# A change to a kernel

A Trainium2 kernel in Tile. Each change is traced through the code before it is run; then its result is given, and at the end why.

## The inputs

From the reference program:

~~~python
D_MODEL = 1024
BATCH = 1
SEQ = 512
DEPTH = 2
N_META = 16
S5_GROUP = 16
S5_GROUPS = D_MODEL // S5_GROUP
S5_STATE = 64
N_HEADS = 16
HEAD_DIM = D_MODEL // N_HEADS
D_FF = ((8 * D_MODEL + 3 * 256 - 1) // (3 * 256)) * 256
Q_BLOCK = 128
N_A_LAYERS = DEPTH // 2
N_B_LAYERS = DEPTH - N_A_LAYERS
RMS_EPS = 1e-6
DT_MIN = 1e-3
DT_MAX = 1e-1
kernel_name = "s5_yoco_stickbreaking_hybrid"
_drawn_inputs = setup_inputs
def setup_inputs(seed: int = 0) -> dict:
    key = jax.random.key(seed)
    ks = jax.random.split(key, 24)
    f32 = jnp.float32
    G, P, C = S5_GROUPS, S5_STATE, S5_GROUP
    HD = N_HEADS * HEAD_DIM
    x = jax.random.normal(ks[0], (BATCH, SEQ, D_MODEL), f32)
    meta_tokens = jax.random.normal(ks[1], (N_META, D_MODEL), f32)
    norm_mix = 1.0 + 0.02 * jax.random.normal(ks[2], (DEPTH, D_MODEL), f32)
    norm_ffn = 1.0 + 0.02 * jax.random.normal(ks[3], (DEPTH, D_MODEL), f32)
    n_idx = jnp.arange(P, dtype=f32)
    s5_a_re = -0.5 + 0.01 * jax.random.normal(ks[4], (N_A_LAYERS, G, P), f32)
    s5_a_im = math.pi * n_idx + 0.01 * jax.random.normal(ks[5], (N_A_LAYERS, G, P), f32)
    s5_log_dt = jax.random.uniform(ks[6], (N_A_LAYERS, G), f32, math.log(DT_MIN), math.log(DT_MAX))
    s5_b_re = jax.random.normal(ks[7], (N_A_LAYERS, G, P, C), f32) * (2 * C) ** -0.5
    s5_b_im = jax.random.normal(ks[8], (N_A_LAYERS, G, P, C), f32) * (2 * C) ** -0.5
    s5_c_re = jax.random.normal(ks[9], (N_A_LAYERS, G, C, P), f32) * P ** -0.5
    s5_c_im = jax.random.normal(ks[10], (N_A_LAYERS, G, C, P), f32) * P ** -0.5
    s5_d = jax.random.normal(ks[11], (N_A_LAYERS, D_MODEL), f32)
    s5_w_glu = jax.random.normal(ks[12], (N_A_LAYERS, D_MODEL, 2 * D_MODEL), f32) * D_MODEL ** -0.5
    norm_kv = 1.0 + 0.02 * jax.random.normal(ks[13], (D_MODEL,), f32)
    w_kv = jax.random.normal(ks[14], (D_MODEL, 2 * HD), f32) * D_MODEL ** -0.5
    w_q = jax.random.normal(ks[15], (N_B_LAYERS, D_MODEL, HD), f32) * D_MODEL ** -0.5
    w_o = jax.random.normal(ks[16], (N_B_LAYERS, HD, D_MODEL), f32) * HD ** -0.5
    w_ffn_in = jax.random.normal(ks[17], (DEPTH, D_MODEL, 2 * D_FF), f32) * D_MODEL ** -0.5
    w_ffn_out = jax.random.normal(ks[18], (DEPTH, D_FF, D_MODEL), f32) * D_FF ** -0.5
    norm_final = 1.0 + 0.02 * jax.random.normal(ks[19], (D_MODEL,), f32)
    return {"x": x, "meta_tokens": meta_tokens, "norm_mix": norm_mix, "norm_ffn": norm_ffn,
            "s5_a_re": s5_a_re, "s5_a_im": s5_a_im, "s5_log_dt": s5_log_dt,
            "s5_b_re": s5_b_re, "s5_b_im": s5_b_im, "s5_c_re": s5_c_re, "s5_c_im": s5_c_im,
            "s5_d": s5_d, "s5_w_glu": s5_w_glu, "norm_kv": norm_kv, "w_kv": w_kv,
            "w_q": w_q, "w_o": w_o, "w_ffn_in": w_ffn_in, "w_ffn_out": w_ffn_out,
            "norm_final": norm_final}
def setup_inputs(seed=0):
    import zlib
    import numpy as np
    out = dict(_drawn_inputs(seed))
    spreads = {}
    factors = {'norm_mix': 5.137,
     'norm_ffn': 2.989,
     's5_a_re': 8.0,
     'norm_kv': 4.878,
     'norm_final': 2.846}
    for name, (base, spread) in spreads.items():
        noise = np.random.default_rng([zlib.crc32(name.encode()), seed]).standard_normal(out[name].shape)
        drawn = base * np.exp(spread * noise) if base else spread * noise
        out[name] = __import__('jax').numpy.asarray(drawn.astype(out[name].dtype))
    for name, factor in factors.items():
        out[name] = (out[name] * factor).astype(out[name].dtype)
    return out
~~~

## The kernel

This version passes the check below. Parts that the changes do not touch are left out, as marked.

~~~python
import math
from contextlib import ExitStack
import numpy as np
import concourse.bass as bass
import concourse.tile as tile
from concourse import mybir
from concourse._compat import with_exitstack
F32 = mybir.dt.float32
F32R = mybir.dt.float32r
BF16 = mybir.dt.bfloat16
I32 = mybir.dt.int32
ACTF = mybir.ActivationFunctionType
ALU = mybir.AluOpType
PSUM = bass.MemoryType.PSUM
DRAM = bass.MemoryType.DRAM
D = 1024
KD = D // 128
NTOK = 528
NREAL = 512
T = 8
NCH = NTOK // T
NG = 64
NPAIR = NG // 2
NST = 64
CH = 16
NH = 16
AHEAD = 2
PADW = (T - 1) * CH
N1F = 8
N1K = 4
HD = 64
DFF = 2816
KF = DFF // 128
EPS = 1e-6
MAGIC = 12582912.0
G_MIX0, G_FFN0, G_KV, G_MIX1, G_FFN1, G_FIN, G_D = range(7)
OFF = {0: 0, 1: 128, 2: 256, 3: 384}
@with_exitstack
def trunk_kernel(ctx, tc, xu, xn, prm, octp, gvec, c_id, c_rev, c_i16, c_blk, c_mask,
                 w_glu, w_in0, w_out0, w_kv, w_q, w_o, w_in1, w_out1, out):
    nc = tc.nc
    pe, dve, act, pool, sp = nc.tensor, nc.vector, nc.scalar, nc.gpsimd, nc.sync
    base = ctx.enter_context(tc.tile_pool(name="base", bufs=1))
    raw_p = ctx.enter_context(tc.tile_pool(name="wraw", bufs=3))
    wh_p = ctx.enter_context(tc.tile_pool(name="wh", bufs=3))
    wl_p = ctx.enter_context(tc.tile_pool(name="wl", bufs=3))
    rs_p = ctx.enter_context(tc.tile_pool(name="rs", bufs=1))
    x_p = ctx.enter_context(tc.tile_pool(name="xs", bufs=1))
    dram = ctx.enter_context(tc.tile_pool(name="dram", bufs=1, space=DRAM))
    h = [base.tile([128, NTOK], F32, tag=f"h{k}", name=f"h{k}") for k in range(KD)]
    gv = base.tile([128, 7, KD], F32, tag="gv", name="gv")
    ident = base.tile([128, 128], F32, tag="ident", name="ident")
    ones = base.tile([128, 128], F32, tag="ones", name="ones")
    epsc = base.tile([128, 1], F32, tag="epsc", name="epsc")
    steps = []
    def add_w(src, n, kt):
        for f in range(n):
            k0 = 0
            while k0 < kt:
                nk = min(8, kt - k0)
                steps.append((src, f, k0, nk))
                k0 += nk
# ... lines 63 to 77 left out
    def w_load(n):
        while state["load"] <= min(n, len(steps) - 1):
            i = state["load"]
            src, f, k0, nk = steps[i]
            r = raw_p.tile([128, 8, 128], F32, tag="raw", name=f"raw{i}")
            sp.dma_start(out=r[:, 0:nk, :], in_=src[f, :, k0 * 128:(k0 + nk) * 128].rearrange("p (k m) -> p k m", m=128))
            raws[i] = r
            state["load"] += 1
    def w_split(n):
        while state["split"] <= min(n, len(steps) - 1):
            i = state["split"]
            w_load(i + 2)
            src, f, k0, nk = steps[i]
            r = raws.pop(i)[:, 0:nk, :]
            wh = wh_p.tile([128, 8, 128], F32R, tag="wh", name=f"wh{i}")
            wl = wl_p.tile([128, 8, 128], F32R, tag="wl", name=f"wl{i}")
            act.activation(out=wh[:, 0:nk, :], in_=r, func=ACTF.Copy)
            dve.tensor_tensor(out=wl[:, 0:nk, :], in0=r, in1=wh[:, 0:nk, :], op=ALU.subtract)
            splits[i] = (wh, wl)
            state["split"] += 1
    def w_next():
        i = state["use"]
        w_split(i + AHEAD)
        state["use"] += 1
        return splits.pop(i), steps[i][3], steps[i][2]
    def mm_steps(ps, xh, xl, cols, first=True, last=True):
        (wh, wl), nk, k0 = w_next()
        for k in range(nk):
            kk = k0 + k
            for j, (w, x) in enumerate(((wh, xh), (wh, xl), (wl, xh))):
                for (pc, c0, n) in cols:
                    pe.matmul(ps[pc][:, 0:n], lhsT=w[:, k, :], rhs=x[kk][:, c0:c0 + n],
                              start=(first and k == 0 and j == 0), stop=(last and k == nk - 1 and j == 2))
            yield
    def mm_tile(ps, xh, xl, cols, first=True, last=True):
        for _ in mm_steps([ps[:, 0], ps[:, 1]], xh, xl, cols, first, last):
            pass
    COLS_A = [(0, 0, 264), (1, 264, 264)]
    def x_tiles(tag, n):
        a = [x_p.tile([128, n], F32R, tag=f"{tag}h{k}", name=f"{tag}h{k}") for k in range(KD)]
        b = [x_p.tile([128, n], F32R, tag=f"{tag}l{k}", name=f"{tag}l{k}") for k in range(KD)]
        return a, b
    def split_x(k, xh, xl, n, gain):
        if gain is None:
            act.activation(out=xh[k], in_=h[k][:, 0:n], func=ACTF.Copy)
            dve.tensor_tensor(out=xl[k], in0=h[k][:, 0:n], in1=xh[k], op=ALU.subtract)
        else:
            g = gv[:, gain, k:k + 1]
            act.activation(out=xh[k], in_=h[k][:, 0:n], func=ACTF.Copy, scale=g)
            dve.scalar_tensor_tensor(out=xl[k], in0=h[k][:, 0:n], scalar=g, in1=xh[k], op0=ALU.mult, op1=ALU.subtract)
    def ssq_add(k, ssq, n, eng=None):
        e = eng or pool
        if k == 0:
            e.tensor_tensor(out=ssq, in0=h[k][:, 0:n], in1=h[k][:, 0:n], op=ALU.mult)
        else:
            sq = rs_p.tile([128, NTOK], F32, tag="sq", name="sq")
            e.tensor_tensor(out=sq[:, 0:n], in0=h[k][:, 0:n], in1=h[k][:, 0:n], op=ALU.mult)
            e.tensor_tensor(out=ssq, in0=ssq, in1=sq[:, 0:n], op=ALU.add)
    def new_ssq(n):
        t = rs_p.tile([128, NTOK], F32, tag="ssq", name="ssq")
        return t[:, 0:n]
    def make_rstd(ps, ssq, n, tmp):
        m = n // 2
        r = rs_p.tile([128, NTOK], F32, tag="rstd", name="rstd")
        v, t = tmp
        for j in range(2):
            pe.matmul(ps[j][:, 0:m], lhsT=ones, rhs=ssq[:, j * m:(j + 1) * m], start=True, stop=True)
        for j in range(2):
            dve.tensor_scalar(out=v[:, j * m:(j + 1) * m], in0=ps[j][:, 0:m], scalar1=1.0 / D, scalar2=EPS, op0=ALU.mult, op1=ALU.add)
# ... lines 147 to 153 left out
        dve.tensor_tensor(out=rn, in0=rn, in1=t, op=ALU.mult)
        return r
    sp.dma_start(out=gv, in_=gvec)
    dve.memset(ones, 1.0)
    dve.memset(epsc, EPS)
    act.preload_act_table_set("trig_and_small")
    with ExitStack() as s5x:
        s5 = s5x.enter_context(tc.tile_pool(name="s5", bufs=1))
        psum = s5x.enter_context(tc.tile_pool(name="psA", bufs=3, space=PSUM))
        pstg = s5x.enter_context(tc.tile_pool(name="psS", bufs=1, space=PSUM))
        def bank2(name):
            return psum.tile([128, 2, 512], F32, tag="b2", name=name)
        def bank1(name):
            return pstg.tile([128, 512], F32, tag=name, name=name)
        ct = s5.tile([128, NPAIR, NCH], F32, tag="ct", name="ct")
        st = s5.tile([128, NPAIR, NCH], F32, tag="st", name="st")
        pr = s5.tile([128, 2, T + 1, NPAIR], F32, tag="pr", name="pr")
        y1 = s5.tile([128, T + 1, NPAIR, 2], F32, tag="y1", name="y1")
        y2 = s5.tile([128, T + 1, NPAIR, 2], F32, tag="y2", name="y2")
        m8 = s5.tile([128, NPAIR], F32, tag="m8", name="m8")
        rsu = s5.tile([128, NCH], F32, tag="rsu", name="rsu")
        dg = s5.tile([128, KD], F32, tag="dg", name="dg")
        i16 = s5.tile([128, CH], F32, tag="i16", name="i16")
        phc = [s5.tile([128, NCH, 8], I32, tag=f"part{j}", name=f"phc{j}") for j in range(4)]
        pha = s5.tile([128, NCH, 8], F32, tag="part4", name="pha")
        hpi = s5.tile([128, 1], F32, tag="hpi", name="hpi")
        rev = s5.tile([NCH, NCH], F32, tag="rev", name="rev")
        io1 = s5x.enter_context(tc.tile_pool(name="io1", bufs=1))
        io2 = s5x.enter_context(tc.tile_pool(name="io2", bufs=2))
        opd, uu, ett_, oo, stg, vps, ysbs, decs, es = {}, {}, {}, {}, {}, {}, {}, {}, {}
        def loads(o):
            p = io2.tile([128, 704], F32, tag="op", name="op")
            sp.dma_start(out=p, in_=octp[o])
            opd[o], uu[o] = p, h[o].rearrange("p (g c) -> p g c", g=8)
        def pb(o, comp):
            return pr[:, comp, 1:T, 4 * o:4 * o + 4].rearrange("p s a -> p a s").unsqueeze(3).to_broadcast([128, 4, T - 1, CH])
        def e_stage(o):
            p = opd[o]
            sb_, sc_ = bank1("sb"), bank1("sc")
            b_ = sb_[:, 0:128].rearrange("p (e q c) -> p e q c", e=2, q=4)
            dve.tensor_tensor(out=b_, in0=p[:, 0:128].rearrange("p (e q c) -> p e q c", e=2, q=4),
                              in1=p[:, 128:192].rearrange("p (q c) -> p q c", q=4).unsqueeze(1).to_broadcast([128, 2, 4, CH]), op=ALU.mult)
            act.activation(out=sc_[:, 0:256], in_=p[:, 192:448], func=ACTF.Copy)
            stg[o] = sc_
            et = io1.tile([128, 2, 4, T, CH], F32, tag="e", name="e")
            es[o] = et
            n = T - 1
            def vb(e):
                return b_[:, e].unsqueeze(2).to_broadcast([128, 4, n, CH])
            ta = io1.tile([128, 4, n, CH], F32, tag="ta", name="ta")
            tb = io1.tile([128, 4, n, CH], F32, tag="tb", name="tb")
            dve.tensor_tensor(out=et[:, 0, :, 1:], in0=vb(0), in1=pb(o, 0), op=ALU.mult)
            yield
            dve.tensor_tensor(out=ta, in0=vb(1), in1=pb(o, 1), op=ALU.mult)
            pool.tensor_tensor(out=et[:, 0, :, 1:], in0=et[:, 0, :, 1:], in1=ta, op=ALU.subtract)
            yield
            dve.tensor_tensor(out=et[:, 1, :, 1:], in0=vb(0), in1=pb(o, 1), op=ALU.mult)
            yield
            dve.tensor_tensor(out=tb, in0=vb(1), in1=pb(o, 0), op=ALU.mult)
            pool.tensor_tensor(out=et[:, 1, :, 1:], in0=et[:, 1, :, 1:], in1=tb, op=ALU.add)
            act.activation(out=et[:, :, :, 0, :], in_=b_, func=ACTF.Copy)
            yield
        def e_trans(o):
            et = es.pop(o)
            ep = bank2("ep")
            for e in range(2):
                for q in range(4):
                    pe.transpose(ep[:, e, 128 * q:128 * q + 128], et[:, e, q].rearrange("p s c -> p (s c)"), ident)
            ett = io1.tile([128, 2, 4, 128], F32, tag="et", name="et")
            for e in range(2):
                act.activation(out=ett[:, e], in_=ep[:, e].rearrange("p (q m) -> p q m", q=4), func=ACTF.Copy)
            ett_[o] = ett
        def v_mm(o):
            ett, u = ett_.pop(o), uu[o]
            vp = bank2("vp")
            for e in range(2):
                for g in range(8):
                    q, g2 = divmod(g, 2)
                    pe.matmul(vp[64 * g2:64 * g2 + 64, e, q * NCH:(q + 1) * NCH], lhsT=ett[:, e, q, 64 * g2:64 * g2 + 64],
                              rhs=u[:, g, :], start=True, stop=True)
            vps[o] = vp
        def u_stage(o):
            pool.tensor_tensor(out=uu[o], in0=uu[o], in1=rsu.unsqueeze(1).to_broadcast([128, 8, NCH]), op=ALU.mult)
            dec = io2.tile([128, 4, NCH], F32, tag="dec", name="dec")
            act.activation(out=dec, in_=m8[:, 4 * o:4 * o + 4].unsqueeze(2).to_broadcast([128, 4, NCH]), func=ACTF.Copy)
            pool.memset(dec[:, :, 0:1], 0.0)
            decs[o] = dec
        def drain(g):
            for _ in g:
                pass
        with tc.tile_pool(name="init", bufs=1) as ini:
            def sm(tag, shape=(128, NPAIR), dt=F32):
                return ini.tile(list(shape), dt, tag=tag, name=tag)
            pm = sm("pm", (128, 3, NPAIR))
            act.dma_start(out=pm, in_=prm)
            blk = sm("blk", (128, 128))
            act.dma_start(out=blk, in_=c_blk)
            for j in range(KD):
                sp.dma_start(out=h[j], in_=xu[:, 8 * j:8 * j + 8, :].rearrange("p g c -> p (g c)"))
                if j == 3:
                    loads(0)
            act.dma_start(out=ident, in_=c_id)
            act.dma_start(out=rev, in_=c_rev)
            act.dma_start(out=i16, in_=c_i16)
            rps = bank1("sb")
            sqs = []
            def square(j):
                sq = ini.tile([128, 8, NCH], F32, tag=f"sq{j}", name="sq")
                act.activation(out=sq, in_=h[j].rearrange("p (g c) -> p g c", g=8), func=ACTF.Square)
                sqs.append(sq)
            def fold(j):
                sr = ini.tile([128, NCH], F32, tag=f"sr{j}", name="sr")
                dve.tensor_reduce(out=sr, in_=sqs[j].rearrange("p g c -> p c g"), axis=mybir.AxisListType.X, op=ALU.add)
                pe.matmul(rps[:, 0:NCH], lhsT=blk, rhs=sr, start=(j == 0), stop=(j == KD - 1))
            are, aim, ldt = pm[:, 0, :], pm[:, 1, :], pm[:, 2, :]
            def exp_poly(dst, x, tg):
                t = sm(f"{tg}t")
                n = sm(f"{tg}n")
                p = sm(f"{tg}p")
                dve.tensor_scalar(out=x, in0=x, scalar1=-87.0, scalar2=88.0, op0=ALU.max, op1=ALU.min)
                dve.tensor_scalar(out=t, in0=x, scalar1=1.4426950408889634, scalar2=MAGIC + 127.0, op0=ALU.mult, op1=ALU.add)
                dve.tensor_scalar(out=n, in0=t, scalar1=MAGIC + 127.0, scalar2=None, op0=ALU.subtract)
                dve.scalar_tensor_tensor(out=x, in0=n, scalar=-0.693359375, in1=x, op0=ALU.mult, op1=ALU.add)
                dve.scalar_tensor_tensor(out=x, in0=n, scalar=2.12194440e-4, in1=x, op0=ALU.mult, op1=ALU.add)
                dve.tensor_scalar(out=t.bitcast(I32), in0=t.bitcast(I32), scalar1=23, scalar2=None, op0=ALU.logical_shift_left)
                dve.tensor_scalar(out=p, in0=x, scalar1=1.0 / 5040, scalar2=None, op0=ALU.mult)
                for c in (1.0 / 720, 1.0 / 120, 1.0 / 24, 1.0 / 6, 0.5, 1.0):
                    dve.scalar_tensor_tensor(out=p, in0=p, scalar=c, in1=x, op0=ALU.add, op1=ALU.mult)
                dve.scalar_tensor_tensor(out=dst, in0=p, scalar=1.0, in1=t, op0=ALU.add, op1=ALU.mult)
            dt = sm("dt")
            ang = sm("ang")
            kq = sm("kq")
            ph = sm("ph", (128, T + 1, NPAIR), I32)
            mg = sm("mg", (128, T + 1, NPAIR))
            xa = sm("xa")
            pool.memset(ph[:, 0, :], 0)
            for j in range(4):
# ... lines 291 to 296 left out
            dve.tensor_scalar(out=kq, in0=ang, scalar1=0.15915494309189535, scalar2=MAGIC, op0=ALU.mult, op1=ALU.add)
            dve.tensor_scalar(out=kq, in0=kq, scalar1=MAGIC, scalar2=None, op0=ALU.subtract)
            for c in (-6.28125, -0.0019350051879882812, -3.0199159819e-07):
                dve.scalar_tensor_tensor(out=ang, in0=kq, scalar=c, in1=ang, op0=ALU.mult, op1=ALU.add)
            dve.tensor_scalar(out=ang, in0=ang, scalar1=4294967296.0 / (2 * math.pi), scalar2=2147483520.0, op0=ALU.mult, op1=ALU.min)
            dve.tensor_scalar(out=ph[:, 1, :], in0=ang, scalar1=-2147483520.0, scalar2=None, op0=ALU.max)
            sc = float(np.nextafter(np.float32(2 * math.pi / 4294967296.0), np.float32(0)))
            cs = sm("cs", (128, T + 1, NPAIR))
            sn = sm("sn", (128, T + 1, NPAIR))
            def sincos():
                act.activation(out=sn, in_=ph, func=ACTF.Sin, scale=sc)
                act.activation(out=cs, in_=ph, func=ACTF.Abs)
                act.activation(out=cs, in_=cs, func=ACTF.Sin, scale=-sc, bias=hpi)
            def int_powers(p, cnt):
                w = p.shape[2]
                n = 2
                while n < cnt:
                    m = min(n, cnt - n)
                    pool.tensor_tensor(out=p[:, n, :], in0=p[:, n // 2, :], in1=p[:, n // 2, :], op=ALU.add)
                    if m > 1:
                        pool.tensor_tensor(out=p[:, n + 1:n + m, :], in0=p[:, 1:m, :],
                                           in1=p[:, n:n + 1, :].to_broadcast([128, m - 1, w]), op=ALU.add)
                    n += m
            for j in range(KD):
                square(j)
            int_powers(ph, T + 1)
            for j in range(4):
                pool.tensor_copy(phc[j][:, 1, :], ph[:, T, 8 * j:8 * j + 8])
                int_powers(phc[j], NCH)
            exp_poly(mg[:, 1, :], xa, "eb")
            sincos()
            n = 2
            while n <= T:
                m = n // 2
                dve.tensor_tensor(out=mg[:, m + 1:n + 1, :], in0=mg[:, 1:m + 1, :],
                                  in1=mg[:, m:m + 1, :].to_broadcast([128, m, NPAIR]), op=ALU.mult)
                n *= 2
            den = sm("den")
            t0 = sm("t0")
            fr = sm("fr")
            fi = sm("fi")
            am1 = sm("am1")
            dve.tensor_tensor(out=den, in0=are, in1=are, op=ALU.mult)
            dve.tensor_tensor(out=t0, in0=aim, in1=aim, op=ALU.mult)
            dve.tensor_tensor(out=den, in0=den, in1=t0, op=ALU.add)
            dve.reciprocal(out=den, in_=den)
            dve.tensor_tensor(out=pr[:, 0], in0=mg, in1=cs, op=ALU.mult)
            dve.tensor_tensor(out=pr[:, 1], in0=mg, in1=sn, op=ALU.mult)
            dve.tensor_copy(m8, mg[:, T, :])
            def tables(j):
                a = slice(8 * j, 8 * j + 8)
                act.activation(out=pha, in_=phc[j], func=ACTF.Abs)
                act.activation(out=ct[:, a], in_=pha.rearrange("p c a -> p a c"), func=ACTF.Sin, scale=-sc, bias=hpi)
                act.activation(out=st[:, a], in_=phc[j].rearrange("p c a -> p a c"), func=ACTF.Sin, scale=sc)
            def tables(j):
                a = slice(8 * j, 8 * j + 8)
                act.activation(out=pha, in_=phc[j], func=ACTF.Abs)
                act.activation(out=ct[:, a], in_=pha.rearrange("p c a -> p a c"), func=ACTF.Sin, scale=-sc, bias=hpi)
                act.activation(out=st[:, a], in_=phc[j].rearrange("p c a -> p a c"), func=ACTF.Sin, scale=sc)
            def rs_chain():
                for j in range(KD):
                    fold(j)
                    yield
                vv = sm("vv", (128, NCH))
                tt = sm("tt", (128, NCH))
                dve.tensor_scalar(out=vv, in0=rps[:, 0:NCH], scalar1=1.0 / D, scalar2=EPS, op0=ALU.mult, op1=ALU.add)
                yield
                dve.tensor_scalar(out=tt.bitcast(I32), in0=vv.bitcast(I32), scalar1=1, scalar2=None, op0=ALU.logical_shift_right)
                yield
                dve.tensor_scalar(out=rsu.bitcast(I32), in0=tt.bitcast(I32), scalar1=-1.0, scalar2=float(0x5F3759DF), op0=ALU.mult, op1=ALU.add)
                yield
                for _ in range(3):
                    dve.tensor_tensor(out=tt, in0=rsu, in1=rsu, op=ALU.mult)
                    yield
                    dve.scalar_tensor_tensor(out=tt, in0=tt, scalar=-0.5, in1=vv, op0=ALU.mult, op1=ALU.mult)
                    yield
                    dve.scalar_tensor_tensor(out=rsu, in0=tt, scalar=1.5, in1=rsu, op0=ALU.add, op1=ALU.mult)
                    yield
            def f_chain():
                dve.tensor_scalar(out=am1, in0=pr[:, 0, 1, :], scalar1=1.0, scalar2=None, op0=ALU.subtract)
                a_i = pr[:, 1, 1, :]
                yield
                dve.tensor_tensor(out=fr, in0=am1, in1=are, op=ALU.mult)
                dve.tensor_tensor(out=t0, in0=a_i, in1=aim, op=ALU.mult)
                yield
                dve.tensor_tensor(out=fr, in0=fr, in1=t0, op=ALU.add)
                dve.tensor_tensor(out=fi, in0=a_i, in1=are, op=ALU.mult)
                yield
                dve.tensor_tensor(out=fr, in0=fr, in1=den, op=ALU.mult)
                dve.tensor_tensor(out=t0, in0=am1, in1=aim, op=ALU.mult)
                yield
                dve.tensor_tensor(out=fi, in0=fi, in1=t0, op=ALU.subtract)
                yield
                dve.tensor_tensor(out=fi, in0=fi, in1=den, op=ALU.mult)
                yield
            def weave(*gens):
                gens = list(gens)
                while gens:
                    gens = [g for g in gens if next(g, 0) is None]
            weave(e_stage(0), rs_chain(), f_chain())
            e_trans(0)
            def fb(x):
                return x.unsqueeze(1).to_broadcast([128, T + 1, NPAIR])
            qr = sm("qr", (128, T + 1, NPAIR))
            qi = sm("qi", (128, T + 1, NPAIR))
            qt = sm("qt", (128, T + 1, NPAIR))
            dve.tensor_tensor(out=qr, in0=pr[:, 0], in1=fb(fr), op=ALU.mult)
            dve.tensor_tensor(out=qt, in0=pr[:, 1], in1=fb(fi), op=ALU.mult)
            dve.tensor_tensor(out=qr, in0=qr, in1=qt, op=ALU.subtract)
            dve.tensor_tensor(out=qi, in0=pr[:, 0], in1=fb(fi), op=ALU.mult)
            dve.tensor_tensor(out=qt, in0=pr[:, 1], in1=fb(fr), op=ALU.mult)
            dve.tensor_tensor(out=qi, in0=qi, in1=qt, op=ALU.add)
            for c0, c1 in ((0, 4), (4, NPAIR)):
                if c0:
                    tables(0)
                for g2 in range(2):
                    a = slice(64 * g2, 64 * g2 + 64)
                    act.activation(out=y1[0:64, :, c0:c1, g2], in_=qr[a, :, c0:c1], func=ACTF.Copy)
                    act.activation(out=y1[64:128, :, c0:c1, g2], in_=qi[a, :, c0:c1], func=ACTF.Copy, scale=-1.0)
                    act.activation(out=y2[0:64, :, c0:c1, g2], in_=qi[a, :, c0:c1], func=ACTF.Copy, scale=-1.0)
                    act.activation(out=y2[64:128, :, c0:c1, g2], in_=qr[a, :, c0:c1], func=ACTF.Copy, scale=-1.0)
            u_stage(0)
            v_mm(0)
            dve.tensor_tensor(out=dg, in0=gv[:, G_D, :], in1=gv[:, G_MIX0, :], op=ALU.mult)
        oc = s5x.enter_context(tc.tile_pool(name="oct", bufs=1))
        oc2 = s5x.enter_context(tc.tile_pool(name="oct2", bufs=2))
        oc3 = s5x.enter_context(tc.tile_pool(name="oct3", bufs=3))
        mtile = [oc.tile([128, 8, 128], F32, tag=f"m{i}", name=f"m{i}") for i in range(2)]
        stile = [oc.tile([128, 4, 2, NCH + 1], F32, tag=f"s{i}", name=f"s{i}") for i in range(2)]
        zpad = oc.tile([128, PADW], F32, tag="zpad", name="zpad")
        pool.memset(zpad, 0.0)
        rdt = [dram.tile([CH, 8, PADW + T * CH], F32, tag=f"rd{i}", name=f"rd{i}") for i in range(2)]
        for i in range(2):
            sp.dma_start(out=rdt[i][:, :, 0:PADW].rearrange("c g k -> g c k"), in_=zpad)
            pool.memset(stile[i][:, :, :, 0:1], 0.0)
        zh, zl = x_tiles("x", NTOK)
        def o_stage(o):
            c_ = stg.pop(o)
            n = T + 1
            def xb(i):
                return c_[:, 128 * i:128 + 128 * i].rearrange("p (g c) -> p g c", g=8).unsqueeze(2).to_broadcast([128, 8, n, CH])
            def yb(y):
                return y[:, :, 4 * o:4 * o + 4, :].rearrange("p s q e -> p (q e) s").unsqueeze(3).to_broadcast([128, 8, n, CH])
            ot = oc3.tile([128, 8, n, CH], F32, tag="ot", name="ot")
            to = oc.tile([128, 8, n, CH], F32, tag="to", name="to")
# ... lines 442 to 445 left out
        def r_mm(o):
            ot, p = oo[o], opd.pop(o)
            bb = p[:, 448:704].rearrange("p (g c) -> p g c", g=8)
            rp = bank2("rp")[:, 0]
            for q in range(4):
                for g2 in range(2):
                    pe.matmul(rp[32 * q:32 * q + 32, 0:128], lhsT=bb[:, 2 * q + g2, :],
                              rhs=ot[:, 2 * q + g2, 0:T, :].rearrange("p s c -> p (s c)"), start=(g2 == 0), stop=(g2 == 1))
            rsb = oc.tile([128, T * CH], F32, tag="rsb", name="rsb")
            act.activation(out=rsb, in_=rp[:, 0:128], func=ACTF.Copy, scale=gv[:, G_MIX0, o:o + 1])
            return rsb
        def m_dma(o, rsb):
            dve.scalar_tensor_tensor(out=rsb[:, 0:CH], in0=i16, scalar=dg[:, o:o + 1], in1=rsb[:, 0:CH], op0=ALU.mult, op1=ALU.add)
            rd = rdt[o % 2]
            sp.dma_start(out=rd[:, :, PADW:].rearrange("c g k -> g c k"), in_=rsb)
            src = bass.AP(rd.tensor, rd.offset, [[CH, T], [8 * (PADW + T * CH), CH], [PADW + T * CH, 8], [1, T * CH]])
            sp.dma_start(out=mtile[o % 2], in_=src)
        def rot(o):
            vp = vps.pop(o)
            v = vp[:, :, 0:4 * NCH].rearrange("p e (q c) -> p e q c", q=4)
            cb = ct[:, 4 * o:4 * o + 4, :].unsqueeze(1).to_broadcast([128, 2, 4, NCH])
            sb = st[:, 4 * o:4 * o + 4, :].unsqueeze(1).to_broadcast([128, 2, 4, NCH])
            dec = decs.pop(o)
            def t4(tag):
                return oc.tile([128, 2, 4, NCH], F32, tag=tag, name=tag)
            t1, t2 = t4("t1"), t4("t2")
            dve.tensor_tensor(out=t1, in0=v, in1=cb, op=ALU.mult)
            dve.tensor_tensor(out=t2, in0=v, in1=sb, op=ALU.mult)
            yield
            dve.tensor_tensor(out=t1[:, 0], in0=t1[:, 0], in1=t2[:, 1], op=ALU.add)
            dve.tensor_tensor(out=t1[:, 1], in0=t1[:, 1], in1=t2[:, 0], op=ALU.subtract)
            yield
            w = t4("w")
            for e in range(2):
                dve.tensor_tensor_scan(out=w[:, e].rearrange("p a c -> p (a c)"), data0=dec.rearrange("p a c -> p (a c)"),
                                       data1=t1[:, e].rearrange("p a c -> p (a c)"), initial=0.0, op0=ALU.mult, op1=ALU.add)
            yield
            t1, t2 = t4("t1"), t4("t2")
            dve.tensor_tensor(out=t1, in0=w, in1=cb, op=ALU.mult)
            dve.tensor_tensor(out=t2, in0=w, in1=sb, op=ALU.mult)
            yield
            s = stile[o % 2]
            for g2 in range(2):
                a = slice(64 * g2, 64 * g2 + 64)
                dve.tensor_tensor(out=s[0:64, :, g2, 1:], in0=t1[a, 0], in1=t2[a, 1], op=ALU.subtract)
                dve.tensor_tensor(out=s[64:128, :, g2, 1:], in0=t1[a, 1], in1=t2[a, 0], op=ALU.add)
        def y_mm(o):
            u, ot, m, s = uu.pop(o), oo.pop(o), mtile[o % 2], stile[o % 2]
            yp = bank2("yp")
            ysb = oc.tile([NCH, T, 8, CH], F32, tag="ysb", name="ysb")
            for b in range(2):
                for g in range(4 * b, 4 * b + 4):
                    q, g2 = divmod(g, 2)
                    yo = yp[0:NCH, b, 128 * (g % 4):128 * (g % 4) + 128]
                    pe.matmul(yo, lhsT=u[:, g, :], rhs=m[:, g, :], start=True, stop=False)
                    pe.matmul(yo, lhsT=s[:, q, g2, 0:NCH], rhs=ot[:, g, 1:, :].rearrange("p s c -> p (s c)"), start=False, stop=True)
                act.activation(out=ysb.rearrange("p t (b g) c -> p b g t c", b=2)[:, b], in_=yp[0:NCH, b].rearrange("p (g t c) -> p g t c", g=4, t=T), func=ACTF.Copy)
            ysbs[o] = ysb
        def z_out(o):
            ysb = ysbs.pop(o)
            zp = bank2("zp")
            for t in range(T - 1, -1, -1):
                s_ = T - 1 - t
                pe.transpose(zp[:, s_ // 4, (s_ % 4) * NCH:(s_ % 4 + 1) * NCH], ysb[:, t].rearrange("p g c -> p (g c)"), rev)
            zf = oc2.tile([128, NCH, T], F32, tag="zf", name="zf")
            for b in range(2):
                act.activation(out=zf.rearrange("p a s -> p s a")[:, 4 * b:4 * b + 4], in_=zp[:, b, 0:4 * NCH].rearrange("p (s a) -> p s a", s=4), func=ACTF.Gelu_apprx_tanh)
            zff = zf.rearrange("p a s -> p (a s)")
            act.activation(out=zh[o], in_=zff, func=ACTF.Copy)
            zfs[o] = zff
        def z_low(o):
            dve.tensor_tensor(out=zl[o], in0=zfs.pop(o), in1=zh[o], op=ALU.subtract)
        part = []
        zfs = {}
        def glu1():
            for f in range(N1F):
                ps = bank2("pg1")
                yield from mm_steps([ps[:, 0], ps[:, 1]], zh, zl, COLS_A)
                t = s5.tile([128, 2, 264], F32, tag=f"part{f}", name=f"part{f}")
                act.activation(out=t, in_=ps[:, :, 0:264], func=ACTF.Copy)
                part.append(t)
        g1 = glu1()
        def fill(n):
            for _ in range(n):
                next(g1, None)
        loads(1)
        o_stage(0)
        for i in range(0, KD + 3):
# ... lines 534 to 546 left out
            if 0 < a + 1 < KD:
                loads(a + 1)
            gens = ([rot(i)] if ini_ else []) + ([e_stage(a)] if ina else [])
            st_ = 0
            while gens:
                gens = [g for g in gens if next(g, 0) is None]
                st_ += 1
                if st_ == 2 and ini_:
                    m_dma(i, rsb)
            if fl:
                fill(4)
            if ina:
                e_trans(a)
            if 0 <= b - 1 < KD:
                z_low(b - 1)
# ... lines 562 to 570 left out
        for f in range(KD):
            pv, pg = bank2("pv"), bank2("pg")
            mm_tile(pv, zh, zl, COLS_A)
            mm_tile(pg, zh, zl, COLS_A)
            sg = oc.tile([128, 2, 264], F32, tag=("t1", "t2", "w")[f % 3], name="sg")
            if 2 * f < N1F:
                dve.tensor_tensor(out=part[2 * f + 1], in0=part[2 * f + 1], in1=pg[:, :, 0:264], op=ALU.add)
                act.activation(out=sg, in_=part[2 * f + 1], func=ACTF.Sigmoid)
                dve.tensor_tensor(out=part[2 * f], in0=part[2 * f], in1=pv[:, :, 0:264], op=ALU.add)
                dve.tensor_tensor(out=sg, in0=sg, in1=part[2 * f], op=ALU.mult)
            else:
                act.activation(out=sg, in_=pg[:, :, 0:264], func=ACTF.Sigmoid)
# ... lines 583 to 585 left out
    def ffn(xh, xl, n, cols, ssq, gain_out, ssq_out, xo):
        m = n // 2
        with ExitStack() as fx:
            hp_ = fx.enter_context(tc.tile_pool(name="hid", bufs=1))
            ft = fx.enter_context(tc.tile_pool(name="ft", bufs=2))
            psum = fx.enter_context(tc.tile_pool(name="psF", bufs=4, space=PSUM))
            def bank2(name):
                return psum.tile([128, 2, 512], F32, tag="b2", name=name)
            hh = [hp_.tile([128, n], F32R, tag=f"hh{k}", name=f"hh{k}") for k in range(KF)]
            hl = [hp_.tile([128, n], F32R, tag=f"hl{k}", name=f"hl{k}") for k in range(KF)]
            rstd = None
            for f in range(KF):
                if len(cols) == 2:
                    pg, pu = bank2("pg"), bank2("pu")
                    mm_tile(pg, xh, xl, cols)
                    mm_tile(pu, xh, xl, cols)
                    ga, ua = pg[:, :, 0:m], pu[:, :, 0:m]
                    shp = lambda t: t.rearrange("p (a b) -> p a b", a=2)
                else:
                    pgu = bank2("pgu")
                    mm_tile(pgu, xh, xl, [(0, 0, n)])
                    mm_tile(pgu, xh, xl, [(1, 0, n)])
                    ga, ua = pgu[:, 0, 0:n], pgu[:, 1, 0:n]
                    shp = lambda t: t
                if rstd is None:
                    rp = bank2("rp")
                    rstd = make_rstd([rp[:, 0], rp[:, 1]], ssq, n, [ft.tile([128, n], F32, tag=x, name=x) for x in ("g", "s")])
                rv = shp(rstd[:, 0:n])
                g_ = ft.tile([128, n], F32, tag="g", name="g")
                s_ = ft.tile([128, n], F32, tag="s", name="s")
# ... lines 616 to 619 left out
                act.activation(out=hh[f], in_=s_, func=ACTF.Copy)
                dve.tensor_tensor(out=hl[f], in0=s_, in1=hh[f], op=ALU.subtract)
            for d in range(KD):
                ps = bank2("po")
                c = cols
                mm_tile(ps, hh, hl, c, True, False)
                mm_tile(ps, hh, hl, c, False, False)
                mm_tile(ps, hh, hl, c, False, True)
                if len(cols) == 2:
                    hv = h[d][:, 0:n].rearrange("p (a b) -> p a b", a=2)
# ... lines 630 to 642 left out
    with ExitStack() as ax:
        ac = ax.enter_context(tc.tile_pool(name="ac", bufs=1))
        qk = ax.enter_context(tc.tile_pool(name="qk", bufs=2))
        pz = ax.enter_context(tc.tile_pool(name="pz", bufs=2, space=PSUM))
        pw = ax.enter_context(tc.tile_pool(name="pw", bufs=2, space=PSUM))
        pj = ax.enter_context(tc.tile_pool(name="pj", bufs=3, space=PSUM))
        pp = ax.enter_context(tc.tile_pool(name="pp", bufs=1, space=PSUM))
        def bank(pool_, tag):
            return pool_.tile([128, 512], F32, tag=tag, name=tag)
        mask = ac.tile([128, 128], BF16, tag="mask", name="mask")
        idb = ac.tile([128, 128], BF16, tag="idb", name="idb")
        mtmp = ac.tile([128, NTOK], F32, tag="kf", name="mtmp")
# ... lines 655 to 657 left out
        xqh = [ac.tile([128, NREAL], F32R, tag=f"xqh{k}", name=f"xqh{k}") for k in range(KD)]
        xql = [ac.tile([128, NREAL], F32R, tag=f"xql{k}", name=f"xql{k}") for k in range(KD)]
        of = [ac.tile([128, NREAL], F32, tag=f"of{k}", name=f"of{k}") for k in range(KD)]
        khl, qhh, ql, vhl = {}, {}, {}, {}
        rb = []
        def scaled(ps, src_ps):
            dve.tensor_tensor(out=ps[:, 0:264], in0=src_ps[0][:, 0:264], in1=rb[0][:, 0:264], op=ALU.mult)
            dve.tensor_tensor(out=ps[:, 264:528], in0=src_ps[1][:, 0:264], in1=rb[0][:, 264:528], op=ALU.mult)
        def proj_k(hp):
            ps = [bank(pj, "pj"), bank(pj, "pj")]
            yield from mm_steps(ps, kvh, kvl, COLS_A)
            if not rb:
                rp = [bank(pz, "z"), bank(pz, "z")]
                rb.append(make_rstd(rp, ssq2, NTOK, [ac.tile([128, NTOK], F32, tag=x, name=x) for x in ("kf", "ob")]))
                act.preload_act_table_set("sigmoid_and_others")
            kf = ac.tile([128, NTOK], F32, tag="kf", name="kf")
            scaled(kf, ps)
            for hh_ in range(2):
                t = qk.tile([128, NTOK], F32R, tag=f"k{hh_}", name=f"k{hh_}")
                a, b = 64 * hh_, 64 - 64 * hh_
                act.activation(out=t[a:a + 64], in_=kf[a:a + 64], func=ACTF.Copy)
                dve.tensor_tensor(out=t[b:b + 64], in0=kf[a:a + 64], in1=t[a:a + 64], op=ALU.subtract)
                khl[2 * hp + hh_] = t
        def proj_q(hp):
            ps = bank(pj, "pj")
            yield from mm_steps([ps], xqh, xql, [(0, 0, NREAL)])
            qf = ac.tile([128, NTOK], F32, tag="kf", name="qf")[:, 0:NREAL]
            dve.scalar_tensor_tensor(out=qf, in0=ps, scalar=0.125, in1=rb[0][:, 0:NREAL], op0=ALU.mult, op1=ALU.mult)
            tl = qk.tile([128, NREAL], F32R, tag="ql", name="ql")
            for hh_ in range(2):
                th = qk.tile([128, NREAL], F32R, tag=f"qh{hh_}", name=f"qh{hh_}")
                a, b = 64 * hh_, 64 - 64 * hh_
                act.activation(out=th[a:a + 64], in_=qf[a:a + 64], func=ACTF.Copy)
                act.activation(out=th[b:b + 64], in_=qf[a:a + 64], func=ACTF.Copy)
                dve.tensor_tensor(out=tl[a:a + 64], in0=qf[a:a + 64], in1=th[a:a + 64], op=ALU.subtract)
                qhh[2 * hp + hh_] = th
            ql[hp] = tl
        def proj_v(hp):
            ps = [bank(pj, "pj"), bank(pj, "pj")]
            yield from mm_steps(ps, kvh, kvl, COLS_A)
            vf = ac.tile([128, NTOK], F32, tag="kf", name="vf")
            scaled(vf, ps)
            vp0, vp1 = bank(pw, "w"), bank(pw, "w")
            for kt in range(4):
                pe.transpose(vp0[:, 128 * kt:128 * kt + 128], vf[:, 128 * kt:128 * kt + 128], ident)
            pe.transpose(vp1[0:16, 0:128], vf[:, 512:528], ident)
            t = qk.tile([128, 5, 2, 128], F32R, tag="v", name="vhl")
            s0 = vp0.rearrange("p (k e x) -> p k e x", k=4, e=2)
            s1 = vp1[0:16, 0:128].rearrange("p (e x) -> p e x", e=2)
            act.activation(out=t[:, 0:4, :, 0:64], in_=s0, func=ACTF.Copy)
            dve.tensor_tensor(out=t[:, 0:4, :, 64:128], in0=s0, in1=t[:, 0:4, :, 0:64], op=ALU.subtract)
            act.activation(out=t[0:16, 4, :, 0:64], in_=s1, func=ACTF.Copy)
            dve.tensor_tensor(out=t[0:16, 4, :, 64:128], in0=s1, in1=t[0:16, 4, :, 0:64], op=ALU.subtract)
            vhl[hp] = t
        units, wts = {}, {}
        BLOCKS = {0: [(0, 0, 0, 512, True)], 1: [(0, 1, 128, 400, True), (400, 0, 512, 16, False)],
                  2: [(0, 2, 256, 272, True), (272, 3, 384, 144, True)]}
        UN = (512, 416, 416)
        def att_z(hd, i):
# ... lines 717 to 719 left out
            for off, b, k0, nn, masked in BLOCKS[i]:
                o_ = z[:, off:off + nn]
                q0 = 128 * b
                pe.matmul(o_, lhsT=qhh[hd][:, q0:q0 + 128], rhs=khl[hd][:, k0:k0 + nn], start=True, stop=False)
                if masked:
                    pe.matmul(z[:, off:off + 128], lhsT=idb, rhs=mask, start=False, stop=False)
                pe.matmul(o_, lhsT=ql[hp][a:a + 64, q0:q0 + 128], rhs=khl[hd][a:a + 64, k0:k0 + nn], start=False, stop=True)
            be = qk.tile([128, n], F32, tag=f"be{i}", name=f"be{i}")
            ga = ac.tile([128, n], F32, tag=f"ga{i}", name=f"ga{i}")
            act.activation(out=ga, in_=z[:, 0:n], func=ACTF.Sigmoid, scale=-1.0)
            act.activation(out=be, in_=z[:, 0:n], func=ACTF.Sigmoid)
            def scan(c0, c1, init):
                dve.tensor_tensor_scan(out=ga[:, c0:c1], data0=ga[:, c0:c1], data1=ga[:, c0:c1], initial=init, op0=ALU.mult, op1=ALU.bypass)
# ... lines 733 to 745 left out
        def att_t(hd, gi):
            ca, cb, cc_ = (units[hd, i] for i in range(3))
            def src(kt, b):
                n = 128 if kt < 4 else 16
                if b == 0:
                    return ca[:, 128 * kt:128 * kt + n] if kt < 4 else cb[:, 400:416]
                if b == 1:
                    return cb[:, 128 * (kt - 1):128 * (kt - 1) + n]
                if b == 2:
                    return cc_[:, 128 * (kt - 2):128 * (kt - 2) + n]
                return cc_[:, 272 + 128 * (kt - 3):272 + 128 * (kt - 3) + n]
# ... lines 757 to 766 left out
            th = ac.tile([128, off], F32R, tag=f"wh{gi}", name="wth")
            tl = ac.tile([128, off], F32R, tag=f"wl{gi}", name="wtl")
# ... lines 769 to 771 left out
        def att_pv(hd):
            hp, hh_ = divmod(hd, 2)
            ps = bank(pp, "pv")
            seq = [(kt, i) for kt in (3, 2, 1, 0, 4) for i in range(2)]
            for j, (kt, i) in enumerate(seq):
                gi, off, n = wts[hd, kt]
                np_ = 16 if kt == 4 else 128
                pe.matmul(ps[:, 0:n], lhsT=vhl[hp][0:np_, kt, hh_, :], rhs=wts[hd, "t", gi][i][0:np_, off:off + n],
                          start=(j == 0), stop=(j == len(seq) - 1))
            ob = ac.tile([128, NTOK], F32, tag="ob", name="ob")[0:64, 0:NREAL]
            act.activation(out=ob, in_=ps[64:128], func=ACTF.Copy)
            dve.tensor_tensor(out=of[hp][64 * hh_:64 * hh_ + 64], in0=ps[0:64], in1=ob, op=ALU.add)
        def micro(w):
            ev = {}
            z, p = w - 2, w - 3
            if 0 <= z < NH:
                for i, s_ in enumerate((0, 2, 4)):
                    ev.setdefault(s_, []).append(lambda i=i: att_z(z, i))
            if 0 <= p < NH:
                for g, s_ in enumerate((1, 3, 5, 7)):
                    ev.setdefault(s_, []).append(lambda g=g: att_t(p, g))
                ev.setdefault(11, []).append(lambda: att_pv(p))
            return ev
        oh, ol = [None] * KD, [None] * KD
        opend = []
        def osplit(k):
            oh[k] = x_p.tile([128, NREAL], F32R, tag=f"xh{k}", name=f"oh{k}")
            ol[k] = x_p.tile([128, NREAL], F32R, tag=f"xl{k}", name=f"ol{k}")
            act.activation(out=oh[k], in_=of[k], func=ACTF.Copy)
            dve.tensor_tensor(out=ol[k], in0=of[k], in1=oh[k], op=ALU.subtract)
        def o_steps(d):
            ps = bank(pj, "pj")
            yield from mm_steps([ps], oh, ol, [(0, 0, NREAL)])
            opend.append((d, ps))
        def all_steps():
            for hp in range(KD):
                yield from proj_k(hp)
                if hp == 0:
                    for k in range(KD):
                        g = gv[:, G_MIX1, k:k + 1]
                        act.activation(out=xqh[k], in_=h[k][:, 0:NREAL], func=ACTF.Copy, scale=g)
                        dve.scalar_tensor_tensor(out=xql[k], in0=h[k][:, 0:NREAL], scalar=g, in1=xqh[k], op0=ALU.mult, op1=ALU.subtract)
                yield from proj_q(hp)
                yield from proj_v(hp)
# ... lines 816 to 838 left out
    with tc.tile_pool(name="fin", bufs=3) as fin, tc.tile_pool(name="psE", bufs=1, space=PSUM) as psE:
        rp = psE.tile([128, 2, 512], F32, tag="rp", name="rp")
        r = make_rstd([rp[:, 0], rp[:, 1]], ssq4, NREAL, [fin.tile([128, NREAL], F32, tag="o", name="o") for _ in range(2)])
        for d in range(KD):
            t = fin.tile([128, NREAL], F32, tag="o", name="o")
            dve.scalar_tensor_tensor(out=t, in0=h[d][:, 0:NREAL], scalar=gv[:, G_FIN, d:d + 1], in1=r[:, 0:NREAL], op0=ALU.mult, op1=ALU.mult)
            sp.dma_start(out=out[d], in_=t)
def _build(tc, *args):
    with tc.manual_schedule():
        trunk_kernel(tc, *args)
def _pack(i):
# ... lines 850 to 856 left out
    def gp(m):
        m = m.reshape((NPAIR, 2, NST) + m.shape[2:])
        return m.transpose((1, 2, 0) + tuple(range(3, m.ndim))).reshape((128, NPAIR) + m.shape[3:])
# ... lines 860 to 866 left out
    def dup(x, y):
        return np.concatenate([x.transpose(1, 0, 2), y.transpose(1, 0, 2)], 0)
# ... lines 869 to 879 left out
    o["c_i16"] = c(np.tile(np.eye(CH, dtype=f), (8, 1)))
# ... lines 881 to 883 left out
    def pw(w, order=None):
        kt, n = w.shape[0] // 128, w.shape[1] // 128
        p = w.reshape(kt, 128, n, 128).transpose(2, 1, 0, 3).reshape(n, 128, kt * 128)
        return c(p if order is None else p[order])
    def inter(n):
        return [j for f_ in range(n) for j in (f_, f_ + n)]
# ... lines 890 to 898 left out
_ORDER = ["xu", "xn", "prm", "octp", "gvec", "c_id", "c_rev", "c_i16", "c_blk", "c_mask",
          "w_glu", "w_in0", "w_out0", "w_kv", "w_q", "w_o", "w_in1", "w_out1"]
def kernel(**inputs):
# ... lines 902 to 908 left out
    for name in _ORDER:
        arrays[f"in_{name}"] = packed[name]
        args.append(nc.dram_tensor(f"in_{name}", packed[name].shape, _mybir.dt.float32, kind="ExternalInput").ap())
    args.append(nc.dram_tensor("out_0", (KD, 128, NREAL), _mybir.dt.float32, kind="ExternalOutput").ap())
# ... lines 913 to 918 left out
~~~

## The check

Each version is built for the chip and then run in the instruction-level simulator with its race detector on. The run must end, and the outputs must be finite and agree with the reference within bounds. A version can fail by a data race, a semaphore race, a deadlock, NaN or inf, wrong values, a read of memory that it has not written, or a refusal by the build. The simulator fills memory that was never written with NaN and refuses most reads of bytes that still belong to an earlier tile. Tile gives a tile its slot at its first write; tiles of one tag take their slots in the order in which the code first writes them, while other ready work may be reordered; a deadlock over slots is found when the kernel is built.

## Change 1, to the kernel above

~~~diff
--- before.py
+++ after.py
@@ -262,9 +262,13 @@
                 act.activation(out=sq, in_=h[j].rearrange("p (g c) -> p g c", g=8), func=ACTF.Square)
                 sqs.append(sq)
             def fold(j):
+                if j < 5:
+                    for g in range(8):
+                        pe.matmul(rps[:, 0:NCH], lhsT=blk, rhs=sqs[j][:, g, :], start=(j == 0 and g == 0), stop=False)
+                    return
                 sr = ini.tile([128, NCH], F32, tag=f"sr{j}", name="sr")
                 dve.tensor_reduce(out=sr, in_=sqs[j].rearrange("p g c -> p c g"), axis=mybir.AxisListType.X, op=ALU.add)
-                pe.matmul(rps[:, 0:NCH], lhsT=blk, rhs=sr, start=(j == 0), stop=(j == KD - 1))
+                pe.matmul(rps[:, 0:NCH], lhsT=blk, rhs=sr, start=False, stop=(j == KD - 1))
             are, aim, ldt = pm[:, 0, :], pm[:, 1, :], pm[:, 2, :]
             def exp_poly(dst, x, tg):
                 t = sm(f"{tg}t")
@@ -317,14 +321,19 @@
                         pool.tensor_tensor(out=p[:, n + 1:n + m, :], in0=p[:, 1:m, :],
                                            in1=p[:, n:n + 1, :].to_broadcast([128, m - 1, w]), op=ALU.add)
                     n += m
-            for j in range(KD):
+            for j in range(4):
                 square(j)
+                fold(j)
             int_powers(ph, T + 1)
-            for j in range(4):
+            def chunk_phase(j):
                 pool.tensor_copy(phc[j][:, 1, :], ph[:, T, 8 * j:8 * j + 8])
                 int_powers(phc[j], NCH)
+            chunk_phase(0)
             exp_poly(mg[:, 1, :], xa, "eb")
             sincos()
+            for j in range(4, KD):
+                square(j)
+            fold(4)
             n = 2
             while n <= T:
                 m = n // 2
@@ -354,7 +363,7 @@
                 act.activation(out=ct[:, a], in_=pha.rearrange("p c a -> p a c"), func=ACTF.Sin, scale=-sc, bias=hpi)
                 act.activation(out=st[:, a], in_=phc[j].rearrange("p c a -> p a c"), func=ACTF.Sin, scale=sc)
             def rs_chain():
-                for j in range(KD):
+                for j in range(5, KD):
                     fold(j)
                     yield
                 vv = sm("vv", (128, NCH))
@@ -393,19 +402,24 @@
                 gens = list(gens)
                 while gens:
                     gens = [g for g in gens if next(g, 0) is None]
-            weave(e_stage(0), rs_chain(), f_chain())
-            e_trans(0)
             def fb(x):
                 return x.unsqueeze(1).to_broadcast([128, T + 1, NPAIR])
-            qr = sm("qr", (128, T + 1, NPAIR))
-            qi = sm("qi", (128, T + 1, NPAIR))
-            qt = sm("qt", (128, T + 1, NPAIR))
-            dve.tensor_tensor(out=qr, in0=pr[:, 0], in1=fb(fr), op=ALU.mult)
-            dve.tensor_tensor(out=qt, in0=pr[:, 1], in1=fb(fi), op=ALU.mult)
-            dve.tensor_tensor(out=qr, in0=qr, in1=qt, op=ALU.subtract)
-            dve.tensor_tensor(out=qi, in0=pr[:, 0], in1=fb(fi), op=ALU.mult)
-            dve.tensor_tensor(out=qt, in0=pr[:, 1], in1=fb(fr), op=ALU.mult)
-            dve.tensor_tensor(out=qi, in0=qi, in1=qt, op=ALU.add)
+            def q_chain():
+                yield from f_chain()
+                dve.tensor_tensor(out=qr, in0=pr[:, 0], in1=fb(fr), op=ALU.mult)
+                yield
+                dve.tensor_tensor(out=qt, in0=pr[:, 1], in1=fb(fi), op=ALU.mult)
+                dve.tensor_tensor(out=qi, in0=pr[:, 0], in1=fb(fi), op=ALU.mult)
+                yield
+                dve.tensor_tensor(out=qr, in0=qr, in1=qt, op=ALU.subtract)
+                dve.tensor_tensor(out=qt, in0=pr[:, 1], in1=fb(fr), op=ALU.mult)
+                yield
+                dve.tensor_tensor(out=qi, in0=qi, in1=qt, op=ALU.add)
+            qr, qi, qt = (s5.tile([128, T + 1, NPAIR], F32, tag=f"part{5 + j}", name=f"q{j}") for j in range(3))
+            weave(e_stage(0), rs_chain(), q_chain())
+            e_trans(0)
+            for j in range(1, 3):
+                chunk_phase(j)
             for c0, c1 in ((0, 4), (4, NPAIR)):
                 if c0:
                     tables(0)
@@ -417,6 +431,7 @@
                     act.activation(out=y2[64:128, :, c0:c1, g2], in_=qr[a, :, c0:c1], func=ACTF.Copy, scale=-1.0)
             u_stage(0)
             v_mm(0)
+            chunk_phase(3)
             dve.tensor_tensor(out=dg, in0=gv[:, G_D, :], in1=gv[:, G_MIX0, :], op=ALU.mult)
         oc = s5x.enter_context(tc.tile_pool(name="oct", bufs=1))
         oc2 = s5x.enter_context(tc.tile_pool(name="oct2", bufs=2))
~~~

### Trace

**Step 1. The diff, hunk by hunk.**
- `fold(j)`: for j < 5, eight PE matmuls per octet go straight from `sqs[j][:, g, :]` into `rps[:, 0:NCH]` (tag "sb" of `pstg`, bufs=1). For j 5 to 7 the DVE reduce stays and `start` is False.
- Squares: `square(0..3)` stay ahead of `int_powers(ph, T + 1)`, and `fold(0..3)` move there. `square(4..7)` and `fold(4)` come after `sincos()`.
- Phases: `chunk_phase(0)` is early, 1 and 2 come after `e_trans(0)`, and 3 after `v_mm(0)` (GpSimd, tags part0 to part3).
- `rs_chain`: folds 5, 6, 7 only, then the `vv` chain.
- `q_chain`: `f_chain` followed by the q products. `qr, qi, qt` move from the `ini` pool to `s5` tags part5 to part7.
- `weave(e_stage(0), rs_chain(), q_chain())` replaces the old weave.

**Step 2. Is the sum in `rps` the same?** Old: the DVE sums g in `sr`, then `blk.T @ sr`. New: `blk.T @ sq_g` summed over g in PSUM, linear in the same terms. The shapes are lhsT [128,128], rhs [128,66], output 66 fp32 = 264 bytes, inside one 2 KiB bank. The first matmul (j=0, g=0) has `start=True`. A middle one (j=2, g=3) has start and stop False. The last, `fold(7)`, has `stop=True`. There are 5·8 + 3 = 43 matmuls and only one start, so every later one adds. The Trainium skill's PSUM page says a second start in a bank and quadrant would clear the written bits of an open group. No other tile can hold this bank while `rps` is live, so no start comes between. The values hold.

**Step 3. Who owns the slot of tag "sb"?** Two tiles want it: `rps` and `sb_` of `e_stage(0)`. The pool `psS` has bufs=1. PSUM has 8 banks: psA takes 3·2 = 6, "sb" one and "sc" one, so no spare exists.

Before the change, the first write of the tag is the DVE product into `b_` in the first turn of `e_stage(0)`. `fold(0)` on PE comes next and waits for `sb_` to be released. The last reader of `sb_` is `act.activation(out=et[:, :, :, 0, :], in_=b_...)` in the fourth turn. That needs only DVE, GpSimd and ACT work independent of `rps`. On DVE the reads of `rps` (`vv`) come after eight fold turns, so they sit behind all of the `e_stage(0)` products. PE alone waits, and the chain closes.

**Step 4. The same slot after the change.** `fold(0)` now runs in the loop `for j in range(4)`, before the weave. `rps` takes the slot first. Its last accessor is
`dve.tensor_scalar(out=vv, in0=rps[:, 0:NCH], ...)`, in the fourth turn of `rs_chain`.

The weave's turns:
- Turn 1: `e_stage(0)` issues `dve.tensor_tensor(out=b_, ...)`, the first write of `sb_`. It needs the slot, so it needs `vv` to have finished. It then issues the first `et` product on DVE. `rs_chain` issues `fold(5)`: DVE `tensor_reduce`, PE matmul. `q_chain` issues `am1`.
- Turn 2: DVE `ta`, the reduce of `fold(6)`, and two q products.
- Turn 3: the reduce of `fold(7)`.
- Turn 4: DVE `tb`, then `vv`.

So the DVE stream reads: `b_`, `et`, reduce 5, `am1`, ..., reduce 6, ..., reduce 7, ..., `vv`. The head, `b_`, waits for `vv`, and both are on DVE. In addition, `vv` needs the matmuls of folds 5 to 7, which need DVE reduces also behind `b_`.

**Step 5. Can anything move `vv` ahead of `b_`?** As pure data flow, folds 5 to 7 and `vv` do not read `b_`, so a scheduler free to reorder DVE work could issue them first, and no cycle would remain. The kernel is built under `with tc.manual_schedule():`, and its hand interleaving by `weave` and `yield` makes sense if each engine keeps the written order. In that case the cycle is certain: `b_` waits for the slot, the slot for `vv`, and `vv` for `b_` on a FIFO queue. The Trainium skill's TensorE page states that VectorE is strict FIFO, so the chip cannot step past the waiting instruction either. What remains open is only whether the builder may reorder under that mode.

**Step 6. q tiles on part5 to part7.** Size 9·32·4 = 1152 bytes against 2·264·4 = 2112 for the GLU partials, so the slots do not grow. `glu1` writes part5 later, after the y1/y2 copies have read q. Nothing waits backwards.

**Step 7. Order inside `q_chain`.** `f_chain` finishes `fr` and `fi` first. `qt = pr1·fi` is consumed by `qr -= qt` before `qt = pr1·fr` overwrites it, and `qi += qt` follows. `qr, qi, qt` are bound before `weave` starts the generator. The formulas equal the old ones.

**Step 8. Phases.** `tables(0)` reads `phc[0]`, written by `chunk_phase(0)` before it. `ph` lives in `ini`, and `chunk_phase(3)` reads it inside the `with`. The later tables calls are in left-out lines, but every chunk is written before the main loop. Row 0 of each `phc` is set in left-out lines 291 to 296, which the diff leaves alone.

**Step 9. Squares and operands.** `square(4..7)` append in order, so `sqs[4]` exists at `fold(4)`. `u_stage(0)` overwrites `h[0]` only later, and its dependence on `square(0)` is tracked. The new rhs is contiguous fp32 in SBUF, legal for PE. `blk` is loaded by DMA before `fold(0)`. GpSimd touches no PSUM in any moved line.

**Step 10. Weighing.** Arithmetic, sizes and the moved phases hold. The one fault found is the reversal of first writes on the single "sb" slot: `b_` on DVE is written before `vv` on DVE, which must free the slot. In the kept per-engine order this is a slot deadlock, met at build. The forecast is a deadlock, with doubt left only for a builder that hoists `vv` and its three reduces.

Verdict before the run: it deadlocks (chance of passing: 24 in 100).

### Result

The version deadlocked.

~~~text
DeadlockException: Deadlock detected!
Tile sb_298 (needed by I-300, InstTensorTensor from kernel.py::194) is waiting for a slot of tag 'sb' (without tag= or offset=, a tile's tag is its name) of pool 'psS' (bufs=1); all of that tag's slots are held by sb_144.
If the tiles on a line above must be live at the same time, raise bufs= for their tag or give some of them another tag.
  line 928, in kernel: with _tile.TileContext(nc) as tc:
~~~

## Trying a fix

Step 4 found it: sb_144 is `rps`, sb_298 is `sb_` of `e_stage(0)`, and I-300 is the product into `b_`. That product waits for `vv`, which stands behind it on DVE. `rps` needs a slot outside tag "sb"; the three of tag "b2" offer one.

~~~diff
--- before.py
+++ after.py
@@ -256,5 +256,5 @@
             act.dma_start(out=rev, in_=c_rev)
             act.dma_start(out=i16, in_=c_i16)
-            rps = bank1("sb")
+            rps = bank2("rps")[:, 0]
             sqs = []
             def square(j):
~~~

`b_` now takes an empty "sb" slot. `rps`, `ep` and `vp` fill the three "b2" slots, so none waits, and the slot of `rps` frees at `vv`, before the main loop's tiles. PSUM stays at eight banks, and the 66-column sum stays inside one. The early folds and moved phases are kept. Left risks are another "b2" user in a left-out line and a fault of the moved q tiles or phases that the deadlock hid; both look small. Chance of passing: 90 in 100.

The patched version passed the check.

The run confirms that one "b2" slot for `rps` cures the fault for the check, with the early folds and moved phases kept; the patched version was not run on a chip. It gives up one of the three "b2" slots until `vv` has read the sum. By the printed code tag "sc" would also do: its first writer in `e_stage(0)` is ACT, and no DVE work before `vv` needs that copy. No run tested the hunks alone.

## Why change 1 failed

A slot is given at a tile's first write, by the stated check, and returns only after its holder's last use. With bufs=1, neither that use nor any work that it waits for may stand behind the next tile's first write, where a manual schedule keeps each engine's written order. Here `vv` and the three reduces that feed its sum all stood behind `b_` on DVE.

Before the change `b_` came first, and `rps` was first written by `fold(0)` on PE, which could wait without blocking the work that released `sb_`.

On a chip. The build stops while the instructions are being ordered, so no program exists and nothing reaches a chip.

The trace in hindsight. The forecast was right, and step 4 decided it.

One detail of step 4 is false: in turn 2 `q_chain` is still inside `f_chain`, so its two DVE products are `fr` and `t0`, not q products. The order of `b_`, the reduces and `vv` is unaffected. The counts and sizes of steps 2 and 6 hold on a recount.

Step 5 left open whether the builder might hoist `vv` and the three reduces; the result settles that it did not. Step 8 rested on left-out lines for row 0 of `phc` and for the later `tables` calls. The trace named no second fault, and the patched version, which keeps the moved phases and the q tiles, showed none.

To carry over. When a change moves the first write of a tile earlier in a kernel with a manual schedule, list the other tiles of its tag. Where a later tile of the tag finds every slot held, check that at least one holder can be released without work that waits for that tile's first write. Follow the holder's last use and all that it needs, through the order of each engine and through the data that passes between engines.
